# Gated-delta mixer prologue on VectorE: where the zero-fill of the level-mask scratch (`zeroed`, aliased on a raw weight slot) is issued

A Trainium2 kernel in raw Bass, reviewed for correctness before it was run.

## The reference

~~~python
import jax, jax.numpy as jnp
from jax import lax
import numpy as np
import math
D_MODEL = 1024
BATCH = 1
SEQ = 256
DEPTH = 2
CHUNK = 64
N_MIXERS = 2
EPS = 1e-6
GDN_QK_HEADS = 8
GDN_V_HEADS = 16
GDN_HEAD_DIM = 128
GDN_QK_WIDTH = GDN_QK_HEADS * GDN_HEAD_DIM
GDN_V_WIDTH = GDN_V_HEADS * GDN_HEAD_DIM
GDN_CONV_CH = 2 * GDN_QK_WIDTH + GDN_V_WIDTH
GDN_IN_WIDTH = GDN_CONV_CH + GDN_V_WIDTH + 2 * GDN_V_HEADS
CONV_WIDTH = 4
FOX_HEADS = 16
FOX_HEAD_DIM = 64
FOX_WIDTH = FOX_HEADS * FOX_HEAD_DIM
FOX_IN_WIDTH = 4 * FOX_WIDTH + FOX_HEADS
Q_BLOCK = 128
N_LAYERS_A = (DEPTH + 1) // 2
N_LAYERS_B = DEPTH // 2
def rmsnorm(x, w):
    xf = x.astype(jnp.float32)
    y = xf * lax.rsqrt(jnp.mean(xf * xf, axis=-1, keepdims=True) + EPS)
    return (y * w.astype(jnp.float32)).astype(x.dtype)
def l2norm(x):
    return x * lax.rsqrt(jnp.sum(x * x, axis=-1, keepdims=True) + EPS)
def causal_depthwise_conv(x, w):
    C = x.shape[-1]
    return lax.conv_general_dilated(
        x, w[:, None, :].astype(x.dtype), window_strides=(1,),
        padding=[(CONV_WIDTH - 1, 0)], dimension_numbers=('NWC', 'WIO', 'NWC'),
        feature_group_count=C)
def gated_delta_rule(q, k, v, g, beta):
    B, S, H, DK = q.shape
    DV = v.shape[-1]
    N = S // CHUNK
    def to_chunks(t):
        t = jnp.moveaxis(t, 2, 1)
        return t.reshape(t.shape[:2] + (N, CHUNK) + t.shape[3:])
    q, k, v, g, beta = (to_chunks(t) for t in (q, k, v, g, beta))
    g = jnp.cumsum(g, axis=-1)
    idx = jnp.arange(CHUNK)
    lower = idx[:, None] >= idx[None, :]
    strict = idx[:, None] > idx[None, :]
    decay = jnp.exp(jnp.where(lower, g[..., :, None] - g[..., None, :], -jnp.inf))
    kb = k * beta[..., None]
    vb = v * beta[..., None]
    L = jnp.where(strict, jnp.einsum('bhncd,bhnsd->bhncs', kb, k) * decay, 0.0)
    eye = jnp.eye(CHUNK, dtype=q.dtype)
    T = lax.linalg.triangular_solve(eye + L, jnp.broadcast_to(eye, L.shape),
                                    left_side=True, lower=True, unit_diagonal=True)
    u = T @ vb
    w = T @ (kb * jnp.exp(g)[..., None])
    attn = jnp.einsum('bhncd,bhnsd->bhncs', q, k) * decay
    q_dec = q * jnp.exp(g)[..., None]
    k_dec = k * jnp.exp(g[..., -1:] - g)[..., None]
    g_last = jnp.exp(g[..., -1])
    xs = tuple(jnp.moveaxis(t, 2, 0) for t in (q_dec, k_dec, u, w, attn, g_last))
    def step(state, inp):
        q_n, k_n, u_n, w_n, a_n, gl_n = inp
        v_new = u_n - jnp.einsum('bhcd,bhde->bhce', w_n, state)
        o = (jnp.einsum('bhcd,bhde->bhce', q_n, state)
             + jnp.einsum('bhcs,bhse->bhce', a_n, v_new))
        state = state * gl_n[..., None, None] + jnp.einsum('bhcd,bhce->bhde', k_n, v_new)
        return state, o
    state0 = jnp.zeros((B, H, DK, DV), q.dtype)
    _, o = lax.scan(step, state0, xs)
    o = jnp.moveaxis(o, 0, 2).reshape(B, H, S, DV)
    return jnp.moveaxis(o, 1, 2)
def gdn_mixer(h, w_in, conv_w, A_log, dt_bias, norm_w, w_out):
    B, S, _ = h.shape
    proj = h @ w_in
    qkv, z, b, a = jnp.split(proj, [GDN_CONV_CH, GDN_CONV_CH + GDN_V_WIDTH,
                                    GDN_CONV_CH + GDN_V_WIDTH + GDN_V_HEADS], axis=-1)
    qkv = jax.nn.silu(causal_depthwise_conv(qkv, conv_w))
    q, k, v = jnp.split(qkv, [GDN_QK_WIDTH, 2 * GDN_QK_WIDTH], axis=-1)
    rep = GDN_V_HEADS // GDN_QK_HEADS
    q = l2norm(q.reshape(B, S, GDN_QK_HEADS, GDN_HEAD_DIM).astype(jnp.float32)) * GDN_HEAD_DIM ** -0.5
    k = l2norm(k.reshape(B, S, GDN_QK_HEADS, GDN_HEAD_DIM).astype(jnp.float32))
    q = jnp.repeat(q, rep, axis=2)
    k = jnp.repeat(k, rep, axis=2)
    v = v.reshape(B, S, GDN_V_HEADS, GDN_HEAD_DIM).astype(jnp.float32)
    beta = jax.nn.sigmoid(b.astype(jnp.float32))
    g = -jnp.exp(A_log.astype(jnp.float32)) * jax.nn.softplus(
        a.astype(jnp.float32) + dt_bias.astype(jnp.float32))
    o = gated_delta_rule(q, k, v, g, beta)
    zg = jax.nn.silu(z.reshape(B, S, GDN_V_HEADS, GDN_HEAD_DIM).astype(jnp.float32))
    o = rmsnorm(o, norm_w) * zg
    return o.reshape(B, S, GDN_V_WIDTH).astype(h.dtype) @ w_out
def forgetting_attention(q, k, v, cum):
    B, S, H, DH = q.shape
    NB = S // Q_BLOCK
    cum_k = jnp.moveaxis(cum, 1, 2)
    q_blocks = jnp.moveaxis(q.reshape(B, NB, Q_BLOCK, H, DH), 1, 0)
    c_blocks = jnp.moveaxis(cum_k.reshape(B, H, NB, Q_BLOCK), 2, 0)
    key_pos = jnp.arange(S)
    def block(inp):
        q_b, c_b, start = inp
        logits = jnp.einsum('bqhd,bkhd->bhqk', q_b, k)
        logits = logits + (c_b[..., :, None] - cum_k[..., None, :])
        q_pos = start + jnp.arange(Q_BLOCK)
        mask = key_pos[None, :] <= q_pos[:, None]
        p = jax.nn.softmax(jnp.where(mask, logits, -jnp.inf), axis=-1)
        return jnp.einsum('bhqk,bkhd->bqhd', p, v)
    o = lax.map(block, (q_blocks, c_blocks, jnp.arange(NB) * Q_BLOCK))
    return jnp.moveaxis(o, 0, 1).reshape(B, S, H, DH)
def fox_mixer(h, w_in, f_bias, qn_w, kn_w, w_out):
    B, S, _ = h.shape
    proj = h @ w_in
    q, k, v, z, f = jnp.split(proj, [FOX_WIDTH, 2 * FOX_WIDTH, 3 * FOX_WIDTH, 4 * FOX_WIDTH], axis=-1)
    shp = (B, S, FOX_HEADS, FOX_HEAD_DIM)
    q = rmsnorm(q.reshape(shp).astype(jnp.float32), qn_w) * FOX_HEAD_DIM ** -0.5
    k = rmsnorm(k.reshape(shp).astype(jnp.float32), kn_w)
    v = v.reshape(shp).astype(jnp.float32)
    log_f = jax.nn.log_sigmoid(f.astype(jnp.float32) + f_bias.astype(jnp.float32))
    cum = jnp.cumsum(log_f, axis=1)
    o = forgetting_attention(q, k, v, cum).reshape(B, S, FOX_WIDTH)
    o = o * jax.nn.silu(z.astype(jnp.float32))
    return o.astype(h.dtype) @ w_out
def first_inputs(seed: int = 0) -> dict:
    key = jax.random.key(seed)
    ks = jax.random.split(key, 20)
    nrm = jax.random.normal
    D = D_MODEL
    dt = jnp.exp(jax.random.uniform(ks[7], (N_LAYERS_A, GDN_V_HEADS),
                                    minval=np.log(1e-3), maxval=np.log(1e-1)))
    return {
        "x": nrm(ks[0], (BATCH, SEQ, D), jnp.float32),
        "c": nrm(ks[1], (BATCH, D), jnp.float32),
        "norm_w": 1.0 + 0.1 * nrm(ks[2], (DEPTH, D), jnp.float32),
        "ada_w": 0.5 * D ** -0.5 * nrm(ks[3], (DEPTH, D, 3 * D), jnp.float32),
        "ada_b": 0.02 * nrm(ks[4], (DEPTH, 3 * D), jnp.float32),
        "a_w_in": D ** -0.5 * nrm(ks[5], (N_LAYERS_A, D, GDN_IN_WIDTH), jnp.float32),
        "a_conv_w": CONV_WIDTH ** -0.5 * nrm(ks[6], (N_LAYERS_A, CONV_WIDTH, GDN_CONV_CH), jnp.float32),
        "a_A_log": jnp.log(jax.random.uniform(ks[8], (N_LAYERS_A, GDN_V_HEADS), minval=1.0, maxval=16.0)),
        "a_dt_bias": dt + jnp.log(-jnp.expm1(-dt)),
        "a_norm_w": 1.0 + 0.1 * nrm(ks[9], (N_LAYERS_A, GDN_HEAD_DIM), jnp.float32),
        "a_w_out": GDN_V_WIDTH ** -0.5 * nrm(ks[10], (N_LAYERS_A, GDN_V_WIDTH, D), jnp.float32),
        "b_w_in": D ** -0.5 * nrm(ks[11], (N_LAYERS_B, D, FOX_IN_WIDTH), jnp.float32),
        "b_f_bias": jax.random.uniform(ks[12], (N_LAYERS_B, FOX_HEADS), minval=1.0, maxval=5.0),
        "b_qn_w": 1.0 + 0.1 * nrm(ks[13], (N_LAYERS_B, FOX_HEAD_DIM), jnp.float32),
        "b_kn_w": 1.0 + 0.1 * nrm(ks[14], (N_LAYERS_B, FOX_HEAD_DIM), jnp.float32),
        "b_w_out": FOX_WIDTH ** -0.5 * nrm(ks[15], (N_LAYERS_B, FOX_WIDTH, D), jnp.float32),
        "final_norm_w": 1.0 + 0.1 * nrm(ks[16], (D,), jnp.float32),
    }
def first_block(x, c, norm_w, ada_w, ada_b, a_w_in, a_conv_w, a_A_log, a_dt_bias, a_norm_w,
              a_w_out, b_w_in, b_f_bias, b_qn_w, b_kn_w, b_w_out, final_norm_w):
    cond = jax.nn.silu(c)
    for i in range(DEPTH):
        mod = cond @ ada_w[i] + ada_b[i]
        shift, scale, gate = jnp.split(mod[:, None, :], 3, axis=-1)
        h = rmsnorm(x, norm_w[i]) * (1 + scale) + shift
        j = i // N_MIXERS
        if i % N_MIXERS == 0:
            y = gdn_mixer(h, a_w_in[j], a_conv_w[j], a_A_log[j], a_dt_bias[j], a_norm_w[j], a_w_out[j])
        else:
            y = fox_mixer(h, b_w_in[j], b_f_bias[j], b_qn_w[j], b_kn_w[j], b_w_out[j])
        x = x + gate * y
    return rmsnorm(x, final_norm_w)
DEPTH_2 = 1
N_HEADS = 16
N_KV_HEADS = 2
GROUP = N_HEADS // N_KV_HEADS
HEAD_DIM = 64
WINDOW = 128
BLOCK = 128
ATTN_SCALE = 1.0 / math.sqrt(HEAD_DIM)
NEG_INF = -1e30
POOL_WINDOWS = (2, 4, 8, 16)
N_POOL_GROUPS = len(POOL_WINDOWS)
POOL_GROUP = 128
POOL_W = N_POOL_GROUPS * POOL_GROUP
Q_W = N_HEADS * HEAD_DIM
KV_W = N_KV_HEADS * HEAD_DIM
IN_W = Q_W + 2 * KV_W + POOL_W + 2 * D_MODEL
SPLITS = (Q_W, Q_W + KV_W, Q_W + 2 * KV_W, Q_W + 2 * KV_W + POOL_W, Q_W + 2 * KV_W + POOL_W + D_MODEL)
PEER_HEADS = 8
N_KEYS = 128
N_EXPERTS = N_KEYS * N_KEYS
D_KEY = 256
D_HALF = D_KEY // 2
PEER_TOPK = 16
PEER_CHUNK = 128
EPS_2 = 1e-5
def rmsnorm_2(x, g):
    xf = x.astype(jnp.float32)
    y = xf * lax.rsqrt(jnp.mean(xf * xf, axis=-1, keepdims=True) + EPS_2)
    return (y * g.astype(jnp.float32)).astype(x.dtype)
def sliding_window_attention(q, k, v, sinks):
    b, s = q.shape[0], q.shape[1]
    nblk = s // BLOCK
    kp = jnp.pad(k, ((0, 0), (BLOCK, 0), (0, 0), (0, 0)))
    vp = jnp.pad(v, ((0, 0), (BLOCK, 0), (0, 0), (0, 0)))
    qb = q.reshape(b, nblk, BLOCK, N_KV_HEADS, GROUP, HEAD_DIM).swapaxes(0, 1)
    sink = sinks.astype(jnp.float32).reshape(1, N_KV_HEADS, GROUP, 1, 1)
    def one_block(args):
        i, qi = args
        start = i * BLOCK
        kb = lax.dynamic_slice_in_dim(kp, start, 2 * BLOCK, axis=1)
        vb = lax.dynamic_slice_in_dim(vp, start, 2 * BLOCK, axis=1)
        sc = jnp.einsum('bqhgd,bkhd->bhgqk', qi, kb).astype(jnp.float32) * ATTN_SCALE
        qpos = start + jnp.arange(BLOCK)
        kpos = start - BLOCK + jnp.arange(2 * BLOCK)
        rel = qpos[:, None] - kpos[None, :]
        mask = (rel >= 0) & (rel < WINDOW) & (kpos[None, :] >= 0)
        sc = jnp.where(mask, sc, NEG_INF)
        sc = jnp.concatenate([sc, jnp.broadcast_to(sink, sc.shape[:-1] + (1,))], axis=-1)
        p = jax.nn.softmax(sc, axis=-1)[..., :-1]
        return jnp.einsum('bhgqk,bkhd->bqhgd', p.astype(vb.dtype), vb)
    o = lax.map(one_block, (jnp.arange(nblk), qb))
    return o.swapaxes(0, 1).reshape(b, s, Q_W)
def multiscale_pool(p, w_grp, scale):
    b, s = p.shape[0], p.shape[1]
    pf = p.astype(jnp.float32).reshape(b, s, N_POOL_GROUPS, POOL_GROUP)
    c = jnp.cumsum(pf, axis=1)
    t1 = jnp.arange(1, s + 1, dtype=jnp.float32)
    outs = []
    for j, w in enumerate(POOL_WINDOWS):
        cj = c[:, :, j]
        lag = jnp.pad(cj, ((0, 0), (w, 0), (0, 0)))[:, :s]
        cnt = jnp.minimum(t1, float(w))[None, :, None]
        outs.append((cj - lag) / cnt - pf[:, :, j])
    pooled = jnp.stack(outs, axis=2).astype(p.dtype)
    y = jnp.einsum('bsgc,gcd->bsgd', pooled, w_grp).reshape(b, s, POOL_W)
    return y * scale
def peer(xn, w_query, sub_keys, u_tab, v_tab):
    b, s, d = xn.shape
    xt = xn.reshape((b * s) // PEER_CHUNK, PEER_CHUNK, d)
    def chunk(xc):
        c = xc.shape[0]
        q = (xc @ w_query).reshape(c, PEER_HEADS, 2, D_HALF)
        sc = jnp.einsum('chpd,hpkd->chpk', q, sub_keys).astype(jnp.float32)
        sv, si = lax.top_k(sc, PEER_TOPK)
        cand = (sv[:, :, 0, :, None] + sv[:, :, 1, None, :]).reshape(c, PEER_HEADS, PEER_TOPK * PEER_TOPK)
        cidx = (si[:, :, 0, :, None] * N_KEYS + si[:, :, 1, None, :]).reshape(c, PEER_HEADS, PEER_TOPK * PEER_TOPK)
        fv, fi = lax.top_k(cand, PEER_TOPK)
        idx = jnp.take_along_axis(cidx, fi, axis=-1)
        g = jax.nn.softmax(fv, axis=-1)
        u = u_tab[idx]
        a = jax.nn.gelu(jnp.einsum('chkd,cd->chk', u, xc).astype(jnp.float32), approximate=False)
        vv = v_tab[idx]
        return jnp.einsum('chk,chkd->cd', (g * a).astype(vv.dtype), vv)
    return lax.map(chunk, xt).reshape(b, s, d)
def second_inputs(seed: int = 0) -> dict:
    key = jax.random.key(seed)
    ks = jax.random.split(key, 16)
    f32 = jnp.float32
    L = DEPTH_2
    nrm = lambda k, shape, std: jax.random.normal(k, shape, f32) * std
    return {
        'x': jax.random.normal(ks[0], (BATCH, SEQ, D_MODEL), f32),
        'ln_mix_g': 1.0 + nrm(ks[1], (L, D_MODEL), 0.05),
        'w_in': nrm(ks[2], (L, D_MODEL, IN_W), D_MODEL ** -0.5),
        'b_in': nrm(ks[3], (L, IN_W), 0.02),
        'attn_sinks': nrm(ks[4], (L, N_HEADS), 0.5),
        'w_attn_up': nrm(ks[5], (L, Q_W, D_MODEL), Q_W ** -0.5),
        'w_pool_grp': nrm(ks[6], (L, N_POOL_GROUPS, POOL_GROUP, POOL_GROUP), POOL_GROUP ** -0.5),
        'pool_scale': 1.0 + nrm(ks[7], (L, POOL_W), 0.1),
        'w_pool_up': nrm(ks[8], (L, POOL_W, D_MODEL), POOL_W ** -0.5),
        'w_o': nrm(ks[9], (L, D_MODEL, D_MODEL), D_MODEL ** -0.5),
        'ln_ffn_g': 1.0 + nrm(ks[10], (L, D_MODEL), 0.05),
        'w_query': nrm(ks[11], (L, D_MODEL, PEER_HEADS * D_KEY), D_MODEL ** -0.5),
        'sub_keys': nrm(ks[12], (L, PEER_HEADS, 2, N_KEYS, D_HALF), D_HALF ** -0.5),
        'u_experts': nrm(ks[13], (L, N_EXPERTS, D_MODEL), D_MODEL ** -0.5),
        'v_experts': nrm(ks[14], (L, N_EXPERTS, D_MODEL), PEER_HEADS ** -0.5),
        'ln_final_g': 1.0 + nrm(ks[15], (D_MODEL,), 0.05),
    }
def second_block(x, ln_mix_g, w_in, b_in, attn_sinks, w_attn_up, w_pool_grp, pool_scale, w_pool_up, w_o,
              ln_ffn_g, w_query, sub_keys, u_experts, v_experts, ln_final_g):
    b, s, _ = x.shape
    h = x
    for l in range(DEPTH_2):
        xn = rmsnorm_2(h, ln_mix_g[l])
        z = xn @ w_in[l] + b_in[l]
        q, k, v, pz, ga, gp = jnp.split(z, SPLITS, axis=-1)
        q = q.reshape(b, s, N_KV_HEADS, GROUP, HEAD_DIM)
        k = k.reshape(b, s, N_KV_HEADS, HEAD_DIM)
        v = v.reshape(b, s, N_KV_HEADS, HEAD_DIM)
        y_a = sliding_window_attention(q, k, v, attn_sinks[l]) @ w_attn_up[l]
        y_p = multiscale_pool(pz, w_pool_grp[l], pool_scale[l]) @ w_pool_up[l]
        merged = jax.nn.sigmoid(ga) * y_a + jax.nn.sigmoid(gp) * y_p
        h = h + merged @ w_o[l]
        h = h + peer(rmsnorm_2(h, ln_ffn_g[l]), w_query[l], sub_keys[l], u_experts[l], v_experts[l])
    return rmsnorm_2(h, ln_final_g)
def setup_inputs(seed=0):
    out = dict(first_inputs(seed))
    for name, value in second_inputs(seed + 1).items():
        if name != "x":
            out[name + "_2"] = value
    return out
def reference(
    x, c, norm_w, ada_w, ada_b, a_w_in, a_conv_w, a_A_log, a_dt_bias, a_norm_w, a_w_out, b_w_in,
    b_f_bias, b_qn_w, b_kn_w, b_w_out, final_norm_w, ln_mix_g_2, w_in_2, b_in_2, attn_sinks_2,
    w_attn_up_2, w_pool_grp_2, pool_scale_2, w_pool_up_2, w_o_2, ln_ffn_g_2, w_query_2,
    sub_keys_2, u_experts_2, v_experts_2, ln_final_g_2,
):
    x = first_block(
        x, c, norm_w, ada_w, ada_b, a_w_in, a_conv_w, a_A_log, a_dt_bias, a_norm_w, a_w_out,
        b_w_in, b_f_bias, b_qn_w, b_kn_w, b_w_out, final_norm_w,
    )
    return second_block(
        x, ln_mix_g_2, w_in_2, b_in_2, attn_sinks_2, w_attn_up_2, w_pool_grp_2, pool_scale_2,
        w_pool_up_2, w_o_2, ln_ffn_g_2, w_query_2, sub_keys_2, u_experts_2, v_experts_2,
        ln_final_g_2,
    )
_drawn_inputs = setup_inputs
def setup_inputs(seed=0):
    import zlib
    import numpy as np
    out = dict(_drawn_inputs(seed))
    spreads = {}
    factors = {'b_qn_w': 3.872, 'b_kn_w': 3.876, 'b_in_2': 2.671, 'attn_sinks_2': 6.22}
    for name, (base, spread) in spreads.items():
        noise = np.random.default_rng([zlib.crc32(name.encode()), seed]).standard_normal(out[name].shape)
        drawn = base * np.exp(spread * noise) if base else spread * noise
        out[name] = __import__('jax').numpy.asarray(drawn.astype(out[name].dtype))
    for name, factor in factors.items():
        out[name] = (out[name] * factor).astype(out[name].dtype)
    return out
~~~

## The kernel before

This version passed the check below.

Parts that the change does not touch are left out, as marked.

~~~python
from contextlib import ExitStack
import concourse.bass as bass
from concourse import mybir
F32 = mybir.dt.float32
R32 = mybir.dt.float32r
B16 = mybir.dt.bfloat16
U32 = mybir.dt.uint32
ALU = mybir.AluOpType
ACT = mybir.ActivationFunctionType
AX_X = mybir.AxisListType.X
P = 128
D = 1024
KC = D // P
S = 256
TT = S // P
TW = 256
NEG = -1.0e30
GQ = 8
GV = 16
GCONV = 4096
FH = 16
FD = 64
IN_BLOCKS = 30
PH = 8
TK = 16
E0 = 72
NG = 64
NK = 128
N_ADA = 8
T_AIN = N_ADA
T_AOUT = T_AIN + 24
T_BIN = T_AOUT + 8
T_BOUT = T_BIN + 16
T_CIN = T_BOUT + 4
T_PUP = T_CIN + 15
T_AUP = T_PUP + 4
T_WO = T_AUP + 4
T_WQ = T_WO + 4
T_END = T_WQ + 8
B_ORDER = [12, 13, 14, 15, 0, 4, 8, 1, 5, 9, 2, 6, 10, 3, 7, 11]
C_ORDER = [4, 5, 6, 7, 8, 9, 10, 11, 12, 13, 14, 0, 1, 2, 3]
def program(nc, x, c, norm_w, ada_w, ada_b, a_w_in, a_conv_w, a_A_log, a_dt_bias, a_norm_w, a_w_out,
# ... lines 43 to 46 left out
    with ctx:
        def sb(name, shape, dt=F32):
            return ctx.enter_context(nc.sbuf_tensor(name, shape, dt))
        def sem(name):
            return ctx.enter_context(nc.semaphore(name))
        AR = sb("arena", [P, 32768])
        RAW01 = sb("raw01", [P, 2 * KC * TW])
        WHI = sb("w_hi", [P, 2, KC, TW], R32)
        WLO = sb("w_lo", [P, 2, KC, TW], R32)
        XHI = sb("x_hi", [P, KC, S], R32)
        XLO = sb("x_lo", [P, KC, S], R32)
        SMALL = sb("small", [P, 2624])
        CONDR = sb("cond_rows", [P, KC, P])
        def at(off, n, tensor=AR):
            return tensor[:, off:off + n]
        RAW = [at(0, 2048, RAW01), at(2048, 2048, RAW01), at(28672, 2048), at(30720, 2048)]
        RAW = [r.rearrange("p (k n) -> p k n", k=KC) for r in RAW]
        X = at(0, 2048).rearrange("p (a n) -> p a n", a=TT)
        GATE = at(2048, 2048).rearrange("p (l n) -> p l n", l=2)
        BLK = at(4096, 8192).rearrange("p (b t) -> p b t", t=S)
        ZB = at(12288, 4096).rearrange("p (b t) -> p b t", t=S)
        T0 = 16384
        XN = at(T0, 2048).rearrange("p (a n) -> p a n", a=TT)
        H = at(T0 + 2048, 2048).rearrange("p (k t) -> p k t", k=KC)
        JUNK = at(T0 + 4096, 2048).rearrange("p (a n) -> p a n", a=TT)
# ... lines 72 to 82 left out
        COLS = small(238)
        TAILW = small(256 + 128)
        SEL3 = small(16)
        SELB = small(8).bitcast(B16)
        small(58)
        OHI = SMALL[:, pos[0] - 1024:pos[0]].rearrange("p (u q n) -> p u q n", u=2, q=4)
        OHJ = CONDR[:, :, :].rearrange("p (u q) n -> p u q n", u=2)
        NSC = small(16).rearrange("p (l k) -> p l k", l=2)
        NSH = small(16).rearrange("p (l k) -> p l k", l=2)
# ... lines 92 to 97 left out
        MC = small(16)
# ... lines 99 to 105 left out
        TWA = TAILW.rearrange("p (k n) -> p k n", k=KC)
        TWB = TWA[:, :, 16:32]
# ... lines 108 to 110 left out
        NGT = pshare[:, 0:32].rearrange("p (c h) -> p c h", c=2)
        BT = pshare[:, 32:64].rearrange("p (c h) -> p c h", c=2)
        EGT = pshare[:, 64:80]
        NBE = pshare[:, 80:96]
        NM = pshare[:, 96:100].rearrange("p (g a) -> p g a", g=2)
        SUMS = pshare[:, 100:104].rearrange("p (g a) -> p g a", g=2)
        ESK = pshare[:, 104:108].rearrange("p (g a) -> p g a", g=2)
        RC = pshare[:, 108:112].rearrange("p (g a) -> p g a", g=2)
        HKT = pshare.rearrange("p (a t) -> p a t", a=3)
        ps = [ctx.enter_context(nc.psum_tensor(f"ps{b}", [P, 512], F32)) for b in range(8)]
# ... lines 121 to 172 left out
        MSUM = RAW[2][:, 0, :]
        SSP = MC[:, 0:8].rearrange("p (t u) -> p t u", t=TT)
        SSB = MC[:, 8:10]
        WO_BANKS = [ps[1], ps[0], ps[2], ps[3]]
        SQUARES = at(T0 + 2048, 2048).rearrange("p (t n) -> p t n", t=TT)
        SSY = MC[:, 8:16].rearrange("p (t u) -> p t u", t=TT)
        YB = MC2
        JUNKY = at(T0 + 6144, 2048).rearrange("p (a n) -> p a n", a=TT)
        RSTD1 = MC[:, 2:4]
        Y = at(T0 + 2048, 2048).rearrange("p (a n) -> p a n", a=TT)
# ... lines 183 to 229 left out
        CW, CN, CB, CP, CMX, CFF, CAN, CQN, CKN, CC = 0, 128, 144, 174, 178, 186, 194, 195, 196, 197
        CADA = 206
        VEC_ROWS = 110
# ... lines 233 to 246 left out
        CR = [two(at(T0 + 5120 + 512 * s_, 512)) for s_ in range(2)]
        CY = [two(at(T0 + 6144 + 512 * s_, 512)) for s_ in range(2)]
        BG = at(T0 + 10752, 512)
        TLY = AR[0:16, T0 + 9984:T0 + 10240]
        TLE = AR[0:16, T0 + 10240:T0 + 10496]
        TLL = AR[0:16, T0 + 10496:T0 + 10752]
        SQ, RN = [temp(512)], [temp(512)]
        EG = [temp(128), temp(128)]
        OS = [temp(256)]
# ... lines 256 to 259 left out
        for g_ in range(2):
            for lst, n in ((GBh, 512), (DT, 256), (KKb, 256), (LT, 256), (AT, 256), (QD, 128), (BV, 256),
                           (XX, 512), (VN, 256), (S1h, 128), (KD, 128), (R1, 128)):
                lst.append(temp(n))
                if lst is XX:
                    xx_at.append(off[0] - n)
        zeroed = at(2048 * (T_AOUT % 4), 2048, RAW01)
        Pm = [[(zeroed[:, 512 * j:512 * j + 512] if j < 4 else GBh[j - 4])[:, 256 * g_:256 * g_ + 256] for g_ in range(2)]
              for j in range(6)]
        LT, AT, QD, BV, XX, KD = [LT], [AT], [QD], [BV], [XX], [KD]
# ... lines 270 to 273 left out
        BGR = AR[0:16, T0 + 9984:T0 + 10496]
        BGM = AR[0:16, T0 + 8192:T0 + 8448].bitcast(B16)
        LMASK = at(27648, 1024)
# ... lines 277 to 297 left out
        ROWS = [ps[6], ps[7]]
        DIAG = two(at(26880, 256))
        GATEW = [at(4096 + 2048 * u, 2048).rearrange("p (k n) -> p k n", k=KC) for u in range(4)]
        ADA_W = RAW + GATEW
# ... lines 302 to 311 left out
        NCB = at(aq + 4608, 256)
# ... lines 313 to 315 left out
        RES = at(T0 + 10240, 512)
        FNW = at(2048, 1024)
# ... lines 318 to 321 left out
        SEL = two(at(12288 + 3584, 256))
        MG = at(12288, 2048).rearrange("p (b t) -> p b t", t=S)
        PL = at(T0, 1024).rearrange("p (j t) -> p j t", j=4)
        PLb = at(T0 + 1024, 1024).rearrange("p (j t) -> p j t", j=4)
        INV = at(T0 + 2048, 1024).rearrange("p (j t) -> p j t", j=4)
        PO = at(T0 + 3072, 1024).rearrange("p (j t) -> p j t", j=4)
        WG = at(11776, 512).rearrange("p (j d) -> p j d", j=4)
        SKR = at(4096, 2048).rearrange("p (m d) -> p m d", d=P)
        SKT = at(T0 + 4096, 2048).rearrange("p (m k) -> p m k", k=P)
        QP = two(at(T0 + 6144, 1024))
        SC = at(12288, 4096).rearrange("p (h n) -> p h n", h=PH)
        o_ = T0 + 7168
        SCS, TMP = at(o_, 512), at(o_ + 512, 512)
        TV = at(o_ + 1024, 64).rearrange("p (a k) -> p a k", k=TK)
        TI = at(o_ + 1088, 64).bitcast(U32).rearrange("p (a k) -> p a k", k=TK)
        FV = at(o_ + 1152, 32).rearrange("p (a k) -> p a k", k=TK)
        FI = at(o_ + 1184, 32).bitcast(U32).rearrange("p (a k) -> p a k", k=TK)
        CAND, CTMP = two(at(o_ + 1216, 512)), two(at(o_ + 1728, 512))
        EQ = at(o_ + 2240, 1024).rearrange("p (q m) -> p q m", q=2)
        PLC = ps[2][:, 224:288].bitcast(U32).rearrange("p (q m) -> p q m", q=2)
        PLF = ps[2][:, 0:64].rearrange("p (q m) -> p q m", q=2)
        TIF = ps[2][:, 64:128].rearrange("p (a k) -> p a k", k=TK)
        TVA = ps[2][:, 128:192].rearrange("p (a k) -> p a k", k=TK)
        ONE = ps[2][:, 192:224].rearrange("p (a k) -> p a k", k=TK)
        FVA = at(28672, 256).rearrange("p (t h k) -> p t h k", t=TT, h=PH)
        IDX = at(28928, 768).rearrange("p (a n) -> p a n", a=3)
        WSUM = at(29696, 16)
        SQP = MC[:, 0:4].rearrange("p (t h) -> p t h", t=TT)
        SQB = MC[:, 4:6]
        GB, WT = ps[2], ps[3][:, 0:256]
        GW = AR[:, :].rearrange("p (e t) -> p e t", t=S)
        URAW = [RAW01[:, 1024 * s_:1024 * s_ + 1024] for s_ in range(2)]
        UT = [RAW01[:, 2048 + 1024 * s_:3072 + 1024 * s_] for s_ in range(2)]
        VRAW = [RAW01[:, o:o + 1024] for o in (0, 1024, 2048, 3072)]
        whf, wlf = WHI[:, :, :, :].rearrange("p s k n -> p (s k n)"), WLO[:, :, :, :].rearrange("p s k n -> p (s k n)")
        UTH, UTL = ([f[:, 1024 * s_:1024 * s_ + 1024] for s_ in (2, 3, 0, 1)] for f in (whf, wlf))
        VH, VL = UTH, UTL
        GAH, GAL = XHI[:, 0:4, :], XLO[:, 0:4, :]
# ... lines 360 to 1163 left out
        def _(v):
# ... lines 1165 to 1171 left out
            def split_x(r, src, k=KC):
                for half in range(2):
                    ks = slice(half * k // 2, (half + 1) * k // 2)
                    v.wait_ge(xhi_ready, 2 * r + half + 1)
                    v.tensor_tensor(XLO[:, ks, :], src[:, ks, :], XHI[:, ks, :].bitcast(F32), ALU.subtract).then_inc(x_split, 1)
            def norm(r):
                if r:
                    v.wait_ge(x_ready, r + 1)
                v.wait_ge(nt_rstd, r + 1)
                for t in range(TT):
                    xn, x_ = XN[:, t, :], X[:, t, :]
                    if r == 4:
                        xn = xn.rearrange("p (k q i) -> p q k i", k=KC, q=4)
                        x_ = x_.rearrange("p (q k i) -> p q k i", k=KC, q=4)
                    v.tensor_scalar(xn, x_, rstd[:, t:t + 1], None, ALU.mult).then_inc(nt_xn, 1)
            pieces = [4]
            def residual(base, u, l):
                product(base, 0, u)
                cols = slice((u % 4) * TW, (u % 4) * TW + TW)
                if l is not None:
                    v.wait_ge(res_m, pieces[0])
                    r3 = two(RES)
                    v.tensor_tensor(r3, two(bank(base, u)[:, :]), bcast(GATE[:, l, cols], 2), ALU.mult).then_inc(bank_free, 1)
                    v.wait_ge(bank_free, product_no(base, 0, u) + 2)
                    v.tensor_tensor(X[:, :, cols], X[:, :, cols], r3, ALU.add).then_inc(res_m, 1)
                else:
                    v.tensor_tensor(X[:, :, cols], X[:, :, cols], two(bank(base, u)[:, :]), ALU.add).then_inc(bank_free, 1)
                pieces[0] += 1
            def row_norm(r, w):
                v.wait_ge(nt_rstd, r + 1)
                for t in range(TT):
                    v.scalar_tensor_tensor(X[:, t, :], X[:, t, :], rstd[:, t:t + 1], w, ALU.mult, ALU.mult).then_inc(nt_row, 1)
            v.sem_inc(bank_free, 2)
            v.sem_inc(ada_free, 2)
            v.wait_ge(cond_ready, 1)
            v.tensor_copy(CONDR[:, :, :], condT.unsqueeze(2).broadcast_to([P, KC, P])).then_inc(cond_ready, 1)
            sums = [0]
            def weighted_sum(n, blocks):
                w, first = ADA_W[n], blocks[0]
                v.wait_ge(ada_in[n], 16)
                v.tensor_scalar(w[:, first, :], w[:, first, :], condT[:, first:first + 1], None, ALU.mult).then_inc(mod_sum, 1)
                sums[0] += 1
                for kk in blocks[1:]:
                    v.wait_ge(mod_sum, sums[0])
                    v.scalar_tensor_tensor(w[:, first, :], w[:, kk, :], condT[:, kk:kk + 1], w[:, first, :],
                                           ALU.mult, ALU.add).then_inc(mod_sum, 1)
                    sums[0] += 1
            def to_columns(n):
                v.wait_ge(raw_free, 4 + n + 1)
                if n:
                    v.wait_ge(mod_sum, sums[0])
                v.tensor_tensor(DIAG, two(ps[n % 2][:, 0:TW]), bcast(ident, 2), ALU.mult).then_inc(ada_free, 1)
                v.wait_ge(ada_free, n + 3)
                v.tensor_reduce(MC[:, 2 * n:2 * n + 2], DIAG, AX_X, ALU.add).then_inc(mod_sum, 1)
                sums[0] += 1
            to_columns(0)
            v.wait_ge(cols_T, 2)
            v.tensor_copy(COLS, ps[2][:, 0:238]).then_inc(cols_ready, 1)
            weighted_sum(2, range(8))
            for n in (1, 2, 3):
                to_columns(n)
            v.wait_ge(x_in, 16)
            v.sem_inc(x_ready, 1)
            norm(0)
            to_columns(4)
            to_columns(5)
            weighted_sum(7, range(4, 8))
            to_columns(6)
            to_columns(7)
            def modulation(l, shift, scale, n):
                bias = COLS[:, CADA + 16 * l:CADA + 16 * l + 16]
                v.tensor_tensor(NSH[:, l, :], shift, bias[:, 0:8], ALU.add).then_inc(mod_cols, 1)
                v.scalar_tensor_tensor(NSC[:, l, :], scale, 1.0, bias[:, 8:16], ALU.add, ALU.add).then_inc(mod_cols, 1)
                v.wait_ge(mod_cols, n + 2)
                v.tensor_tensor(NSC[:, l, :], NSC[:, l, :], COLS[:, CN + 8 * l:CN + 8 * l + 8], ALU.mult).then_inc(mod_cols, 1)
            v.wait_ge(mod_sum, 20)
            v.wait_ge(cols_ready, 1)
            modulation(0, MC[:, 0:8], MC[:, 8:16], 0)
            v.wait_ge(mod_cols, 3)
            def shifted_rows(l, vector_done):
                def scaled(k):
                    v.wait_ge(nt_T, 4 * l + k // 2 + 1)
                    v.tensor_scalar(H[:, k, :], bo_block(k), NSC[:, l, k:k + 1], NSH[:, l, k:k + 1],
                                    ALU.mult, ALU.add).then_inc(vector_done, 1)
                def low(k):
                    v.wait_ge(nt_h, KC * l + k + 1)
                    v.tensor_tensor(XLO[:, k, :], H[:, k, :], XHI[:, k, :].bitcast(F32), ALU.subtract).then_inc(wo_lo, 1)
                scaled(0)
                scaled(1)
                low(0)
                scaled(4)
                low(1)
                scaled(5)
                for k in range(2, KC):
                    low(k)
                v.sem_inc(x_split, 2)
            shifted_rows(0, mod_sum)
            v.wait_ge(lo_ready, 1)
            lo(T_AIN, 0, 1)
            lo(T_AIN, 0, 2)
            v.wait_ge(mod_T, 1)
            v.wait_ge(rows_in, 16 * 8)
            def gates(l, banks):
                for h in range(2):
                    v.tensor_tensor(GATE[:, l, 512 * h:512 * h + 512], GATE[:, l, 512 * h:512 * h + 512], banks[h][:, :],
                                    ALU.add).then_inc(gate_ready, 1)
            v.tensor_copy(sink, ps[5][:, 0:16])
            v.tensor_scalar(nsink, ps[5][:, 0:16], -1.0, None, ALU.mult)
            v.memset(qn2, 0.0).then_inc(mod_cols, 1)
            v.wait_ge(mod_cols, 4)
            for g in range(2):
                rows = slice(64 * g, 64 * g + 64)
                v.tensor_scalar(qn2[rows, g:g + 1], COLS[rows, CQN:CQN + 1], FD ** -0.5, None, ALU.mult)
            v.memset(BG3, 0.0)
            v.wait_ge(tail_act, 1)
            v.tensor_scalar(TLY, ps[2][32:48, 0:256], heads16[32:48, 1:2], None, ALU.add).then_inc(tail_dve, 1)
            v.wait_ge(tail_act, 4)
            v.scalar_tensor_tensor(TLE, TLY, 0.0, TLL, ALU.max, ALU.add).then_inc(tail_dve, 1)
            v.wait_ge(tail_dve, 2)
            v.tensor_scalar(TLY, TLE, eA[0:16, 0:1], -1.0, ALU.mult, ALU.mult).then_inc(tail_dve, 1)
            v.wait_ge(tail_dve, 3)
            for cc in range(2):
                v.tensor_tensor_scan(BG[0:16, cc * 128:cc * 128 + 128], ones[0:16, :], TLY[:, cc * 128:cc * 128 + 128],
                                     0.0, ALU.mult, ALU.add).then_inc(tail_dve, 1)
            v.tensor_tensor(SEL3, ident[:, 0:16], ident[:, 32:48], ALU.add).then_inc(tail_dve, 1)
            v.wait_ge(tail_dve, 5)
            v.tensor_copy(BG3[0:16, :], BG[0:16, :]).then_inc(tail_dve, 1)
            v.wait_ge(tail_dve, 7)
            v.tensor_tensor(SELB, SEL3, ident[:, 64:80], ALU.add).then_inc(tail_dve, 1)
            v.tensor_tensor(BGR, BG[0:16, :], BG3[0:16, :], ALU.subtract).then_inc(tail_dve, 1)
            v.wait_ge(tail_dve, 9)
            v.tensor_copy(BGM, BGR).then_inc(tail_dve, 1)
            v.wait_ge(tail_dve, 10)
            v.tensor_copy(BG3[32:48, :], BGM).then_inc(tail_dve, 1)
            v.tensor_tensor(BGR, BGR, BGM, ALU.subtract).then_inc(tail_dve, 1)
            v.wait_ge(tail_dve, 12)
            v.tensor_copy(BG3[64:80, :], BGR).then_inc(tail_dve, 1)
            def convolve(i, u, low=True):
                if low:
                    lo(T_AIN, i, u + 2)
                v.wait_ge(cv_y, 8 * i + 2 * u + 2)
                for n, (tap, b) in enumerate(((2, 0), (2, 1), (1, 0), (1, 1), (0, 0), (0, 1))):
                    sh = 3 - tap
                    if n >= 2:
                        v.wait_ge(cv_acc, 24 * i + 6 * u + (n - 1))
                    v.scalar_tensor_tensor(CY[u % 2][:, b, sh:S], CR[u % 2][:, b, 0:S - sh],
                                           COLS[:, bass.ds(8 * i + (2 * u + b + 32 * tap), 1)],
                                           CY[u % 2][:, b, sh:S], ALU.mult, ALU.add).then_inc(cv_acc, 1)
            for u in range(4):
                convolve(0, u, u > 0)
            with v.Fori(0, 3) as i:
                for u in range(4, 8):
                    convolve(i, u)
            for u in range(7):
                lo(T_AIN + 16, 0, u + 2)
            v.wait_ge(tail_tr, 1)
            v.tensor_scalar(pshare[:, 0:32], ps[3][:, 0:32], -1.0, None, ALU.mult).then_inc(tail_dve, 1)
            v.tensor_copy(pshare[:, 32:64], ps[3][:, 32:64]).then_inc(tail_dve, 1)
            v.wait_ge(tail_dve, 15)
            v.wait_ge(tail_act, 5)
            v.scalar_tensor_tensor(NBE, BT[:, 1, :], -1.0, EGT, ALU.mult, ALU.mult).then_inc(tail_nbe, 1)
            v.wait_ge(masks_a, 1)
            v.wait_ge(tail_nbe, 1)
            v.wait_ge(tail_dve, 15)
            v.sem_inc(g_norm, 4)
            with v.Fori(0, GQ // 2) as i:
                for g in range(2):
                    v.wait_ge(g_rn, 2 * i + (g + 1))
                    q, k = BLK[:, bass.ds(2 * i + g, 1), :], BLK[:, bass.ds(2 * i + (g + 8), 1), :]
                    v.scalar_tensor_tensor(q, q, P ** -0.5, RN[g][:, 0:256].unsqueeze(1), ALU.mult, ALU.mult).then_inc(g_norm, 1)
                    v.tensor_tensor(k, k, RN[g][:, 256:512].unsqueeze(1), ALU.mult).then_inc(g_norm, 1)
            v.wait_ge(g_norm, 4 + 2 * GQ)
            def decays(r):
                if r.at:
                    v.wait_ge(h_kd, r.count(2))
                    v.wait_ge(h_at, r.count(2))
                for g in range(2):
                    v.wait_ge(h_eg, r.nth(g))
                    v.tensor_tensor(two(DT[g]), two(ROWS[g][:, 0:256]), bcast(negu, 2), ALU.add).then_inc(h_dta, 1)
            def keys(r):
                v.wait_ge(g_kk, r.count(1, 1))
                v.tensor_tensor(KKs, two(ps[6][:, 0:256]), bcast(strict, 2), ALU.mult).then_inc(g_kks, 1)
            def betas(r):
                v.wait_ge(g_kks, r.count(1, 1))
                for g in range(2):
                    v.tensor_tensor(two(KKb[g]), two(ROWS[g][:, 256:512]), KKs, ALU.mult).then_inc(h_xm, 1)
            def lowers(r):
                for g in range(2):
                    v.wait_ge(h_dt, r.nth(g, 2))
                    v.wait_ge(h_xm, r.nth(g, 1, 0, 2))
                    v.tensor_tensor(LT[r.side][g], KKb[g], DT[g], ALU.mult).then_inc(h_lt, 1)
            def starts(r):
                for g in range(2):
                    v.wait_ge(h_lt, r.nth(g))
                    v.wait_ge(h_vT, r.nth(g))
                    xt = two(XX[r.side][g][:, 256:512])
                    v.tensor_tensor(xt, two(LT[r.side][g]), bcast(nm1T, 2), ALU.mult).then_inc(h_xm, 1)
                for g in range(2):
                    v.wait_ge(h_xm, r.nth(g, 1, 1, 2))
                    xt = two(XX[r.side][g][:, 256:512])
                    v.tensor_tensor(xt, xt, bcast(ident, 2), ALU.add).then_inc(h_xt, 1)
            def mask_level(r, j):
                for g in range(2):
                    v.wait_ge(h_p, r.nth(g, 1, j, 6))
                    n, b = 32 >> j, 2 << j
                    v.tensor_tensor(left(Pm[j][g], j, 2), left(ps[2 + 2 * g][:, 0:256], j, 2),
                                    left(lvl[j], j, 1).broadcast_to([P, 2, n, b]), ALU.mult).then_inc(h_pm, 1)
            def close_level(r, j):
                for g in range(2):
                    v.wait_ge(h_d, r.nth(g, 1, j, 6))
                    b = 2 << j
                    done = ps[3 + 2 * g][:, :].rearrange("p (q m h b) -> p q m h b", q=2, h=2, b=b)[:, :, :, 0, :]
                    xx = left_and_right(r.side, g, j)
                    if j == 5:
                        xx, done = xx[:, 1, :, :], done[:, 1, :, :]
                    v.tensor_tensor(xx, xx, done, ALU.subtract).then_inc(h_xx, 1)
            def remainder(r):
                for g in range(2):
                    v.wait_ge(h_s3, r.nth(g, 1, 2, 4))
                    v.wait_ge(h_bv, r.nth(g, 2))
                    v.scalar_tensor_tensor(R1[g], B2[g][:, 0:128], NBE[:, r.heads[g]:r.heads[g] + 1],
                                           BV[r.side][g][:, 128:256], ALU.mult, ALU.add).then_inc(h_og, 1)
            def normed(r, g):
                v.wait_ge(h_orn, r.nth(g))
                v.wait_ge(h_os, r.nth(g))
                v.scalar_tensor_tensor(OS[g], OS[g], COLS[:, CAN:CAN + 1], RNo[g], ALU.mult, ALU.mult).then_inc(h_og, 1)
                v.wait_ge(h_og, r.nth(g, 1, 1, 2))
                zb = ZB[:, r.heads[g], :]
                v.tensor_tensor(zb, OS[g], zb, ALU.mult).then_inc(h_out, 1)
            def modulator(r):
                v.wait_ge(raw_free, r.count(1, 8 + N_ADA + 1))
                v.tensor_scalar(MC[:, 2 * r.at:2 * r.at + 2], ps[6][:, 0:2], 1.0, None, ALU.mult).then_inc(ada_free, 1)
            def inner(i, f, n):
                mask_level(i, 0)
                if f and f.at:
                    normed(Round(f.at - 1), 1)
                close_level(i, 0)
                mask_level(i, 1)
                if n:
                    keys(n)
                close_level(i, 1)
                if f:
                    remainder(f)
                mask_level(i, 2)
                if n:
                    decays(n)
                close_level(i, 2)
                if n:
                    betas(n)
                mask_level(i, 3)
                if n:
                    lowers(n)
                close_level(i, 3)
                if n:
                    starts(n)
                mask_level(i, 4)
                modulator(i)
                if f:
                    normed(f, 0)
                close_level(i, 4)
                mask_level(i, 5)
                close_level(i, 5)
            v.sem_inc(h_out, 2)
            v.memset(zeroed, 0.0)
            for b_ in GBh:
                v.memset(b_, 0.0)
            keys(Round(0))
            v.wait_ge(bias_in, 32)
            v.wait_ge(raw_free, 8 + N_ADA)
            gates(0, (ps[3], ps[5]))
            decays(Round(0))
            betas(Round(0))
            lowers(Round(0))
            starts(Round(0))
            rounds(inner)
            lo(T_AOUT, 0, 1)
            normed(Round(GQ - 2), 1)
            remainder(Round(GQ - 1))
            for g in range(2):
                normed(Round(GQ - 1), g)
            v.wait_ge(ada_free, 10 + GQ)
            modulation(1, MC[:, 0:8], MC[:, 8:16], 4)
            for u in range(1, 4):
                lo(T_AOUT, 0, u + 1)
            split_x(2, ZB[:, 8:16, :])
            for u in range(3):
                lo(T_AOUT + 4, 0, u + 1)
            v.wait_ge(gate_ready, 2)
            for h in range(2):
                cols = slice(512 * h, 512 * h + 512)
                product(T_AOUT + 4, 0, 2 * h + 1)
                for t in range(TT):
                    v.tensor_tensor(RES, ps[2 + 2 * t + h][:, :], GATE[:, 0, cols], ALU.mult).then_inc(aout_T, 1)
                    v.wait_ge(aout_T, 3 * h + t + 1)
                    v.tensor_tensor(X[:, t, cols], X[:, t, cols], RES, ALU.add).then_inc(res_m, 1)
                    v.wait_ge(res_m, 2 * h + t + 1)
                if h == 0:
                    lo(T_AOUT + 4, 0, 4)
                    v.wait_ge(nt_ss, 2 + 1)
                    v.tensor_scalar(SQB, SQP[:, :, 0], 1.0 / D, 1e-6, ALU.mult, ALU.add).then_inc(aout_T, 1)
            v.sem_inc(x_ready, 1)
            norm(1)
            shifted_rows(1, ada_free)
            lo(T_BIN, 0, 1)
            lo(T_BIN, 0, 2)
            v.wait_ge(raw_free, 8 + N_ADA + GQ + 4)
            gates(1, ps[6:8])
            lo(T_BIN, 0, 3)
            v.memset(NCB, 0.0)
            v.memset(aKG[0], 0.0)
            v.memset(aKG[1], 0.0)
            v.memset(at(aq + 2048, 512), 0.0)
            v.wait_ge(tail_T, 2)
            v.tensor_scalar(fY, ps[2][0:16, 0:256], heads16[0:16, 2:3], None, ALU.add).then_inc(b_y, 1)
            lo(T_BIN, 0, 4)
            lo(T_BIN, 0, 5)
            v.wait_ge(b_g, 3)
            v.tensor_scalar(fE, fY, 0.0, None, ALU.min).then_inc(b_y, 1)
            v.wait_ge(b_y, 2)
            v.tensor_tensor(fL, fL, fE, ALU.subtract).then_inc(b_y, 1)
            v.wait_ge(b_y, 3)
            for cc in range(2):
                v.tensor_tensor_scan(NCB[0:16, cc * 128:cc * 128 + 128], ones[0:16, :], fL[:, cc * 128:cc * 128 + 128],
                                     0.0 if cc == 0 else NCB[0:16, 127:128], ALU.mult, ALU.add).then_inc(b_y, 1)
                v.wait_ge(b_y, 4 + cc)
            v.tensor_copy(aKG[0][64:80, :], NCB[0:16, :]).then_inc(b_y, 1)
            v.tensor_copy(aKG[1][0:16, :], NCB[0:16, :]).then_inc(b_y, 1)
            for n in range(6, 8):
                lo(T_BIN, 0, n)
            def queries_b(j):
                v.wait_ge(a_rn, j + 1)
                for g in range(2):
                    rows = slice(64 * g, 64 * g + 64)
                    v.scalar_tensor_tensor(aQ[rows, g, :], BLK[rows, j, :], qn2[rows, g:g + 1], aRN[rows, 0:256],
                                           ALU.mult, ALU.mult).then_inc(a_qk, 1)
                    v.scalar_tensor_tensor(aKG[g][rows, :], BLK[rows, j + 8, :], COLS[rows, CKN:CKN + 1],
                                           aRN[rows, 256:512], ALU.mult, ALU.mult).then_inc(a_qk, 1)
            def queries_c(it):
                v.wait_ge(bank_free, product_no(T_CIN, 0, 11 + it // 2) + 2)
                for g in range(2):
                    v.tensor_scalar(aQ[:, g, :], BLK[:, it, :], qm2[:, g:g + 1], None, ALU.mult).then_inc(a_qk, 1)
            def values(j):
                v.wait_ge(a_vt, j + 1)
                for g in range(2):
                    v.tensor_copy(aVP[:, :, g, 64 * g:64 * g + 64], two(ps[7][:, 0:256])[:, :, 64 * g:64 * g + 64]).then_inc(a_vp, 1)
            def softmax(k):
                for g in range(2):
                    v.wait_ge(a_lg, nth_pass(k, g))
                    for t in range(2):
                        lo_, hi_ = (0, 128) if t == 0 else (128, 384)
                        v.tensor_reduce(NM[:, g, t:t + 1], ps[2 + 2 * g][:, lo_:hi_], AX_X, ALU.max, negate=True)                         .then_inc(a_nm if k < 8 else a_mx, 1)
                    if k >= 8:
                        v.wait_ge(a_mx, nth_pass(k - 8, g, 2))
                        head = 2 * (k - 8) + g
                        for t in range(2):
                            v.tensor_scalar(NM[:, g, t:t + 1], NM[:, g, t:t + 1], nsink[:, head:head + 1], None, ALU.min).then_inc(a_nm, 1)
                for g in range(2):
                    if k < 8:
                        v.wait_ge(a_pr, nth_pass(k, g, 2))
                    else:
                        v.wait_ge(a_sk, nth_pass(k - 8, g))
                        v.tensor_tensor(SUMS[:, g, :], SUMS[:, g, :], ESK[:, g, :], ALU.add).then_inc(a_sm, 1)
                        v.wait_ge(a_sm, nth_pass(k - 8, g))
                    v.reciprocal(RC[:, g, :], SUMS[:, g, :]).then_inc(a_rc, 1)
                    v.wait_ge(a_rc, nth_pass(k, g))
                    for t in range(2):
                        lo_, hi_ = (0, 128) if t == 0 else (128, 384)
                        v.tensor_scalar(aPR[g][:, lo_:hi_], aPR[g][:, lo_:hi_], RC[:, g, t:t + 1], None, ALU.mult).then_inc(a_pn, 1)
            def split_low(r, half, to, src):
                v.wait_ge(xhi_ready, 2 * r + half + 1)
                v.tensor_tensor(XLO[:, to, :], src, XHI[:, to, :].bitcast(F32), ALU.subtract).then_inc(x_split, 1)
            v.sem_inc(a_out, 1)
            queries_b(0)
            for k in range(8):
                softmax(k)
                values(k)
                first = 7 + 3 * (k // 2)
                if k < 6:
                    lo(T_BIN, 0, first + 1 if k % 2 == 0 else first + 3)
                elif k == 6:
                    split_low(4, 0, slice(0, 4), BLK[:, 24:28, :])
                if k < 7:
                    queries_b(k + 1)
                if k < 6 and k % 2 == 0:
                    lo(T_BIN, 0, first + 2)
                v.wait_ge(a_o, k + 1)
                zb = BLK[:, k + 24, :]
                v.tensor_tensor(zb, ps[6][:, 0:256], zb, ALU.mult).then_inc(a_out, 1)
            split_low(4, 1, slice(4, 8), BLK[:, 28:32, :])
            for u in range(4):
                lo(T_BOUT, 0, u + 1)
                if u == 3:
                    v.wait_ge(nt_ss, 4 + 12)
                    v.tensor_reduce(YB, SSY[:, :, 0:3], AX_X, ALU.add).then_inc(fin_bias, 1)
                    v.wait_ge(fin_bias, 1)
                    v.tensor_scalar(YB, YB, 1.0 / D, 1e-5 * 1e-6, ALU.mult, ALU.add).then_inc(fin_bias, 1)
                residual(T_BOUT, u, 1)
                if u == 0:
                    v.wait_ge(fn_in, 32)
                cols = slice(TW * u, TW * u + TW)
                v.wait_ge(res_m, 5 + u)
                v.tensor_tensor(Y[:, :, cols], X[:, :, cols], bcast(FNW[:, cols], 2), ALU.mult).then_inc(nt_xn, 1)
            v.sem_inc(x_ready, 2)
            v.wait_ge(nt_ss, 4 + 14)
            v.tensor_reduce(ss, SSP, AX_X, ALU.add).then_inc(fin_bias, 1)
            v.wait_ge(fin_bias, 3)
            v.scalar_tensor_tensor(YB, ss, 1e-5 / D, YB, ALU.mult, ALU.add).then_inc(fin_bias, 1)
            v.wait_ge(nt_xn, 4 + 4)
            v.wait_ge(nt_rstd, 2 + 1)
            for half in range(2):
                for t in range(TT):
                    cols = slice(512 * half, 512 * half + 512)
                    v.tensor_scalar(XN[:, t, cols], Y[:, t, cols], rstd[:, t:t + 1], None, ALU.mult).then_inc(nt_xn, 1)
            for k in range(KC):
                if k % 2 == 0:
                    v.wait_ge(nt_h, 16 + k + 2)
                v.scalar_tensor_tensor(XLO[:, k, :], bo_block(k), COLS[:, CMX + k:CMX + k + 1], XHI[:, k, :].bitcast(F32),
                                       ALU.mult, ALU.subtract).then_inc(wo_lo, 1)
            v.sem_inc(x_split, 2)
# ... lines 1591 to 1701 left out
            with v.Fori(0, PH) as i:
                n_ = [0]
                STEPS = 46
# ... lines 1705 to 1863 left out
        def _(pe):
# ... lines 1865 to 1980 left out
            A_, B_ = [ps[2], ps[4]], [ps[3], ps[5]]
# ... lines 1982 to 2179 left out
            def logits(k, kd=None):
# ... lines 2181 to 2185 left out
                for g in range(2):
                    L = ps[2 + 2 * g]
                    K_ = aKG[g] if k < 8 else kd
# ... lines 2189 to 2424 left out
_NAMES = ['x', 'c', 'norm_w', 'ada_w', 'ada_b', 'a_w_in', 'a_conv_w', 'a_A_log', 'a_dt_bias', 'a_norm_w', 'a_w_out',
# ... lines 2426 to 2428 left out
def kernel(**inputs):
# ... lines 2430 to 2434 left out
    for name in _NAMES:
        a = np.ascontiguousarray(inputs[name])
        arrays[f"in_{name}"] = a
        args.append(nc.dram_tensor(f"in_{name}", a.shape, mybir.dt.from_np(a.dtype), kind="ExternalInput").ap())
    args.append(nc.dram_tensor("out_x", (1, S, D), F32, kind="ExternalOutput").ap())
# ... lines 2440 to 2443 left out
~~~

## The change

The triangular-inverse levels keep their masked factors `Pm[0..3]` in a raw weight slot that must be zero outside the blocks each level writes. The change issues that 2048-column fill as soon as VectorE has made its last low split before the rounds, ahead of the wait on `tail_tr`. The fill then runs while VectorE would otherwise wait for the transposed gate tail, and the path from key normalisation to `keys(Round(0))` gets shorter.

~~~diff
--- before.py
+++ after.py
@@ -1323,8 +1323,9 @@
                 for u in range(4, 8):
                     convolve(i, u)
             for u in range(7):
                 lo(T_AIN + 16, 0, u + 2)
+            v.memset(zeroed, 0.0)
             v.wait_ge(tail_tr, 1)
             v.tensor_scalar(pshare[:, 0:32], ps[3][:, 0:32], -1.0, None, ALU.mult).then_inc(tail_dve, 1)
             v.tensor_copy(pshare[:, 32:64], ps[3][:, 32:64]).then_inc(tail_dve, 1)
             v.wait_ge(tail_dve, 15)
@@ -1431,9 +1432,8 @@
                 close_level(i, 4)
                 mask_level(i, 5)
                 close_level(i, 5)
             v.sem_inc(h_out, 2)
-            v.memset(zeroed, 0.0)
             for b_ in GBh:
                 v.memset(b_, 0.0)
             keys(Round(0))
             v.wait_ge(bias_in, 32)
~~~

## The check

The check is the build for the chip, then a run in the instruction-level simulator with its race detector on. The run must end, and the outputs must be finite and agree with the reference within bounds. The ways it can end:

A. it passes
B. a data race: two accesses to the same memory (SBUF, PSUM or DRAM) that nothing orders, a PSUM bank conflict among them
C. a semaphore race: a wait that different increments can meet, or an increment or clear that is not ordered with a wait and can change what the wait sees
D. deadlock or hang: instructions wait on each other for ever, whether the build finds the cycle, the simulator stops, or the run times out
E. NaN or inf turns up in an output or on the way
F. wrong values: finite, but they differ from the reference by more than the check allows
G. a read of memory that was never written or still holds another tile's data, or an access out of bounds
H. the build refuses the kernel: no space, an operand or instruction that the hardware rules do not allow, or a check of the builder such as low-precision accumulation
I. the chip stops the program with an error

## The review, before the run

The arithmetic is unchanged: the same zeros reach the same bytes earlier. What can break is ordering on those bytes.

**Which bytes.** `zeroed = at(2048 * (T_AOUT % 4), 2048, RAW01)`. `T_AIN` is 8 and `T_AOUT` is 8 + 24 = 32, so the offset is 0 and `zeroed` is exactly `RAW[0]`. Weight tiles appear to rotate over the four raw slots, so tiles 28, 32 and 36 all use it.

**Who reads `RAW[0]` just before.** The body of `lo` is left out, so its indexing is inferred.
- The convolution uses column `8*i + 2*u + b`, which makes the tile `base + 4*i + u`.
- Calls `lo(T_AIN, …)` run 1, 2, 3, 4, 5, then 6 to 17 over three trips. The final loop gives 18 to 24.
- With 0-based indices, as in `product`, the last call is `lo(T_AIN + 16, 0, 8)`, tile 8 + 24 = 32. This is the first output-projection tile, and it sits in slot 0.
- The later `lo(T_AOUT, 0, 1)` continues with tile 33. The choice of `T_AOUT % 4` fits too: this slot is spent before the rounds.

So the instruction directly before the new `v.memset(zeroed, 0.0)` reads `RAW[0]` to form the low part in `WLO`. The memset overwrites all 2048 columns.

**What orders that read and this write.** No wait lies between them. Issue order on VectorE is not a completion fence, and the file treats it that way even for a write after a read:
- `to_columns` has `if n: v.wait_ge(mod_sum, sums[0])`, which holds the next `DIAG` write until the previous reduce has read it.
- The output-projection loop ends each piece with `v.wait_ge(res_m, 2 * h + t + 1)` before `RES` is rewritten.
- `residual` waits on `res_m` before writing `RES`.

In the old place the memset followed `v.wait_ge(tail_dve, 15)`, `v.wait_ge(tail_nbe, 1)` and `v.wait_ge(g_norm, 4 + 2 * GQ)`. VectorE instructions issued after the last `lo` raise those counts, so reaching them proves that the read of tile 32 had finished. The move removes that cover.

If `lo` were 1-based, the last tile would be 31 in slot 3. Tile 28's read of slot 0 would then be older and probably covered by later `WLO` reuse waits. That reading fits the choice of slot less well.

**Other users of the slot.** The high split must precede `lo`, which subtracts `WHI`, and the load of tile 32 must precede both. The next load into slot 0 already has to wait until the rounds release `Pm`. These look ordered. The gate-weight staging is not shown and stays a small doubt.

**After the fill.** `mask_level` rewrites parts of `Pm` only after many VectorE waits, and TensorE reads behind `h_pm`. An earlier fill makes this safer. `Pm[4]` and `Pm[5]` live in `GBh`, whose memsets do not move.

**Semaphores.** The memset carries no increment in either place. `tail_dve` still reaches 15 through the two `pshare` writes, `g_norm` still gets 4 + 16, and `h_out` is unchanged. There is no new wait, so no new deadlock.

**Build and numerics.** Shape, dtype and engine are as before. An fp32 memset of SBUF is legal. If the subtract finishes first, the values are identical.

**Least trusted place.** The adjacent pair `lo(T_AIN + 16, 0, u + 2)` at u = 6 and `v.memset(zeroed, 0.0)`: an unfenced write after read on `RAW[0]`.

Chances: A 16%, B 77%, C 1%, D 1%, E 1%, F 2%, G 1%, H 1%, I 0%.

Forecast: B

## The result

The version failed with a data race.

~~~text
RaceCondition: Single-core race (core 0)
WRITE(raw01) without proper synchronization with prior op READ(raw01) which is DVE instruction #186, but this WRITE is only synchronized with DVE instructions through #184.
Prior Instruction I-4009 : DVE TensorTensor wait:S[hi_ready]>=25 out=[dt.float32r@w_lo_set:[[4096, 128], [1, 2048]]] in=[dt.float32@raw01_set:[[4096, 128], [1, 2048]], dt.float32@w_hi_set:[[4096, 128], [1, 2048]]] op=AluOpType.subtract  update:S[lo_ready]++1
Current Instruction I-4010 : DVE Memset out=[dt.float32@raw01_set:[[4096, 128], [1, 2048]]] mode=Const constant=0 
~~~

## The repair

A later version passed the same check. Against the failing version:

~~~diff
--- before.py
+++ after.py
@@ -1318,18 +1318,19 @@
                                            COLS[:, bass.ds(8 * i + (2 * u + b + 32 * tap), 1)],
                                            CY[u % 2][:, b, sh:S], ALU.mult, ALU.add).then_inc(cv_acc, 1)
             for u in range(4):
                 convolve(0, u, u > 0)
             with v.Fori(0, 3) as i:
                 for u in range(4, 8):
                     convolve(i, u)
             for u in range(7):
                 lo(T_AIN + 16, 0, u + 2)
+            v.wait_ge(lo_ready, tile_no(T_AOUT, 0, 0))
             v.memset(zeroed, 0.0)
             v.wait_ge(tail_tr, 1)
             v.tensor_scalar(pshare[:, 0:32], ps[3][:, 0:32], -1.0, None, ALU.mult).then_inc(tail_dve, 1)
             v.tensor_copy(pshare[:, 32:64], ps[3][:, 32:64]).then_inc(tail_dve, 1)
             v.wait_ge(tail_dve, 15)
             v.wait_ge(tail_act, 5)
             v.scalar_tensor_tensor(NBE, BT[:, 1, :], -1.0, EGT, ALU.mult, ALU.mult).then_inc(tail_nbe, 1)
             v.wait_ge(masks_a, 1)
             v.wait_ge(tail_nbe, 1)
~~~

## Why

**The conflict.** The failing pair is the last trip of

`for u in range(7): lo(T_AIN + 16, 0, u + 2)`

and the line after it, `v.memset(zeroed, 0.0)`. The tool shows them as I-4009 and I-4010. The first is a subtract that reads 2048 columns of `raw01`. The second is a memset that writes 2048 columns of `raw01`. The hazard is a write after a read, on one engine.

**Why the bytes coincide.** `T_AIN` is 8 and `T_AOUT` is 8 + 24 = 32. So `zeroed = at(2048 * (T_AOUT % 4), 2048, RAW01)` starts at column 0 and is `RAW[0]`.

VectorE issues 2 calls of `lo` before the convolution, 3 in the first four `convolve` calls, 3 × 4 = 12 in the `Fori`, and 7 in the final loop. That is 24. Before the first of them stands `v.wait_ge(lo_ready, 1)`, so one low part is made elsewhere. The last call is therefore the 25th low part, tile 8 + 24 = 32, in slot 32 % 4 = 0. The tool's `wait:S[hi_ready]>=25` agrees.

**Why nothing orders them.** The subtract reports its end only through `S[lo_ready]++1`. The memset has no wait in front of it, so it inherits only what earlier VectorE waits proved. The tool puts that at #184, two short of #186.

Those two are probably the last two `lo` calls. `WLO` has two halves, so the wait for a free half before tile 32 would prove tile 30's split and no more. The body of `lo` is left out, so this is an inference.

**Why the earlier version passed.** There the memset came after `v.wait_ge(tail_dve, 15)`. VectorE raises `tail_dve` 13 times in the tail code and twice in the two `pshare` writes issued after the last `lo`. Reaching 15 needs both of those finished, and VectorE's queue is in order. The later `g_norm` wait gives the same cover. Moving the line dropped all of it.

**The repair.** One line does the work: `v.wait_ge(lo_ready, tile_no(T_AOUT, 0, 0))`. It waits on the count that the reading subtract itself raises. To cover that subtract the value must be 25, since at 24 the subtract of tile 32 could still be running. `tile_no` is left out, but the passing run implies a value that covers it.

This is a cure and not a silenced check, because the wait is met only once the reader has completed. The memset stays ahead of `v.wait_ge(tail_tr, 1)`, so the intended early fill is kept. The repair contains no other change.

**Not settled.** The identity of #185 and #184, the internal waits of `lo`, and the definition of `tile_no` are not shown. The failing run stopped at its first race. The passing run shows that no other was reported once the wait was added. Putting the memset after `v.wait_ge(tail_dve, 15)` should also work, at the cost of the early start (not run).

## On a chip

Nothing shown settles whether this pair does harm on a chip. The Trainium skill's page "VectorE: DVE Perf Modes" measures stale data without a semaphore between consecutive VectorE instructions only for a read after a write, and this is a write after a read. If a zero did land before the subtract read its element, the low part of tile 32's weights would be wrong with no error raised; that follows from the code.

## The review in hindsight

The review forecast B and named the exact pair. The deciding step was to compute `2048 * (T_AOUT % 4)` as offset 0, and then to count the `lo` calls up to tile 32, which uses the same slot. It then asked what the old position had provided, and found the waits on `tail_dve` and `g_norm` that the move gave up. Both points hold.

One hedge could have been narrowed from the printed code. The review kept open that `lo` might be 1-based, with tile 31 in slot 3 as the last tile. But `v.wait_ge(lo_ready, 1)` stands directly before `lo(T_AIN, 0, 1)`. Unless that count is a bare credit, one low part already exists at that point, so argument 1 is the second tile and the indexing is 0-based. Counting on, the last call is the 25th low part, the number that later appears in the tool's `hi_ready` wait.

## What to carry to other kernels

When an instruction is moved earlier, list every wait it used to stand behind and ask which of them protected its operands, even when the instruction carries no semaphore itself. For scratch aliased on a rotating buffer, work out the slot number and find the last reader of that slot. Issue order on VectorE does not satisfy the race detector for a write after a read: put an explicit drain between them, or wait on a count that the reader itself or a later VectorE compute instruction raises, at a value that other increments cannot reach without it.
